# A change to a kernel

A Trainium2 kernel in raw Bass. Each change is traced through the code before it is run; then its result is given, and at the end why.

## The inputs

From the reference program:

~~~python
D_MODEL = 1024
BATCH = 1
SEQ = 256
DEPTH = 1
CHUNK = 64
RET_HEADS = 4
RET_DK = 128
RET_DV = 256
RET_QK_WIDTH = RET_HEADS * RET_DK
RET_V_WIDTH = RET_HEADS * RET_DV
LRU_WIDTH = 1024
LRU_BLOCKS = 4
LRU_BLOCK = LRU_WIDTH // LRU_BLOCKS
LRU_CONV = 4
LRU_C = 8.0
LRU_MIN_RAD = 0.9
LRU_MAX_RAD = 0.999
D_FF = 3 * D_MODEL
FFN_CONV = 3
ROPE_BASE = 10000.0
RMS_EPS = 1e-6
GN_EPS = 1e-6
IN_SIZES = (RET_QK_WIDTH, RET_QK_WIDTH, RET_V_WIDTH, RET_V_WIDTH,
            LRU_WIDTH, LRU_WIDTH, D_MODEL, D_MODEL)
D_IN = sum(IN_SIZES)
SPLIT_POINTS = tuple(sum(IN_SIZES[:i + 1]) for i in range(len(IN_SIZES) - 1))
DEPTH_2 = 2
D_MIX = D_MODEL
GLA_HEADS = 4
GLA_DV = 64
GLA_DK = GLA_DV // 2
GLA_GATE_RANK = 16
GLA_TAU = 16.0
GLA_CHUNK = 64
CONV_CH = D_MIX // 4
CONV_WIDTH = 31
SWA_Q_HEADS = 8
SWA_KV_HEADS = 2
SWA_HEAD_DIM = 64
SWA_WINDOW = 128
SWA_BLOCK = 128
D_FF_2 = 2816
LN_EPS = 1e-5
_drawn_inputs = setup_inputs
def setup_inputs(seed=0):
    out = dict(first_inputs(seed))
    for name, value in second_inputs(seed + 1).items():
        if name != "x":
            out[name + "_2"] = value
    return out
def setup_inputs(seed=0):
    import zlib
    import numpy as np
    out = dict(_drawn_inputs(seed))
    spreads = {}
    factors = {'merge_gate_b': 8.0,
     'ret_gn_w': 4.042,
     'lru_b_r': 52.164,
     'lru_b_i': 29.375,
     'ffn_conv_b': 2.881,
     'conv_ln_b_2': 3.617,
     'lru_conv_b': 3.187,
     'norm2_w': 2.786}
    for name, (base, spread) in spreads.items():
        noise = np.random.default_rng([zlib.crc32(name.encode()), seed]).standard_normal(out[name].shape)
        drawn = base * np.exp(spread * noise) if base else spread * noise
        out[name] = __import__('jax').numpy.asarray(drawn.astype(out[name].dtype))
    for name, factor in factors.items():
        out[name] = (out[name] * factor).astype(out[name].dtype)
    return out
~~~

## The kernel

This version passes the check below. Parts that the changes do not touch are left out, as marked.

~~~python
from contextlib import ExitStack
import numpy as np
import concourse.bass as bass
from concourse import mybir
F32 = mybir.dt.float32
F32R = mybir.dt.float32r
I32 = mybir.dt.int32
U8 = mybir.dt.uint8
ACT = mybir.ActivationFunctionType
ALU = mybir.AluOpType
AX = mybir.AxisListType.X
P = 128
T = 256
TT = T // P
D = 1024
KT = D // P
UC = 256
FT = UC // P
NS = 3
# ... lines 20 to 22 left out
LAYERS = 2
SWH, SWD = 8, 64
# ... lines 25 to 27 left out
LEV = 8
# ... lines 29 to 40 left out
U1_END = U1_DOWN + 12
UL_DOWN = NF2
UL_MIX = NF2 + 12
UL_WOUT = UL_MIX + 9
UL_UP_B = UL_WOUT + 4
UL = UL_UP_B + NF2 + 12
# ... lines 47 to 53 left out
G1_END = G1_UP + NF1
GL = 9
NG = NF2 // 2
# ... lines 57 to 63 stand in the diff
WIDE_ORDER = ((0, 0), (1, 0), (0, 1), (1, 1))
# ... lines 65 to 71 stand in the diff
def tail_passes(units):
    both, last = units[:-HELD], units[-HELD:]
    return [(c, t) for c in both for t in range(TT)] + [(c, t) for t in range(TT) for c in last]
# ... lines 75 to 90 left out
DONE, USED = pass_counts()
# ... lines 92 to 102 left out
def tables():
# ... lines 104 to 116 left out
        after = (a[:, None] > mid[None, :]) & (a[:, None] <= a[None, :])
        before = (a[:, None] > a[None, :]) & (a[:, None] <= mid[None, :])
# ... lines 119 to 125 left out
    alibi = np.where((d >= 0) & (d < P), -d, -1e30)
# ... lines 127 to 132 left out
    names, at, parts = {}, 0, []
# ... lines 134 to 138 left out
    return names, np.concatenate(parts, axis=1), near.transpose(1, 0, 2).reshape(P, -1).astype(np.float32)
# ... lines 140 to 142 left out
def after(eng, s, n, e=0):
# ... lines 144 to 147 left out
def build(nc, io, out):
    with ExitStack() as ctx:
        def sb(name, shape, dt=F32, scope=ctx):
            return scope.enter_context(nc.sbuf_tensor(name, shape, dt))
        def sem(name):
            return ctx.enter_context(nc.semaphore(name))
# ... lines 154 to 161 left out
        raw = [sb(f"raw{s}", [P, KT, UC]) for s in range(NS)]
        w_hi = [sb(f"w_hi{s}", [P, KT, UC], F32R) for s in range(NS)]
        w_lo = [sb(f"w_lo{s}", [P, KT, UC], F32R) for s in range(NS)]
        keep = sb("keep", [P, NKEEP])
        def const(name):
            return keep[:, COLS[name][0]:COLS[name][1]]
        ident, means, headsel = const("ident"), const("means"), const("headsel")
# ... lines 169 to 173 left out
        var4, rs4 = sb("var4", [P, 4]), sb("rs4", [P, 4])
        r_sq = sb("r_sq", [P, 2])
        rb = sb("rb", [P, T])
# ... lines 177 to 180 left out
        sink_row = sb("sink_row", [1, LAYERS * 16])
        sinks = sb("sinks", [P, LAYERS, 16])
# ... lines 183 to 205 left out
        th, hb, ab = (sb(n, [P, m, T], scope=ff) for n, m in (("th", NS), ("hb", 4), ("ab", NS)))
        gu = sb("gu", [P, NS, 2, T], scope=ff)
        ff.close()
        m2 = ExitStack()
        ek = sb("ek", [P, 2, TT, LEV, P], scope=m2)
        qg, kg = sb("qg", [P, T], scope=m2), sb("kg", [P, T], scope=m2)
        vg = sb("vg", [P, TT, 256], scope=m2)
        s_gla = sb("s_gla", [P, TT, GH, P], scope=m2)
# ... lines 214 to 233 stand in the diff
        psm = ctx.enter_context(nc.psum_tensor("psm", [P, 4, 512], F32))
        ps7 = ctx.enter_context(nc.psum_tensor("ps7", [P, 512], F32))
        raw_loaded = [sem(f"raw_loaded{s}") for s in range(NS)]
        w_hi_ready, w_split, unit_used = sem("w_hi_ready"), sem("w_split"), sem("unit_used")
        rg_done, group_evac = sem("rg_done"), sem("group_evac")
        psm_full, psm_free, ps7_full, ps7_free, stat_full = (sem(n) for n in (
            "psm_full", "psm_free", "ps7_full", "ps7_free", "stat_full"))
# ... lines 241 to 263 left out
        near_done, og_sq, yc_ready, yc_sq, silu_in, silu_th, glu_th, gr_th = (sem(n) for n in (
            "near_done", "og_sq", "yc_ready", "yc_sq", "silu_in", "silu_th", "glu_th", "gr_th"))
        up_ready, tap_product, dve_tap, ring_sum, ss_ready, ss_exp, p_ready = (sem(n) for n in (
# ... lines 267 to 286 left out
        RING_SUMS = len(RING_TAPS) - 1
        def x_count(i, t, h):
            return 4 * i + 2 * t + h + 1
        def pair2(bank):
            return bank.rearrange("p (a b) -> p a b", a=2)
        block = ctx.enter_context(nc.Block())
        @block.sync
        def _(sp):
            def fill(c, halves):
                s = c % NS
                if c >= NS:
                    sp.wait_ge(w_split, c - NS + 1)
# ... lines 299 to 317 left out
            cols = [at + UC * i for at, m in ((0, 2), (512, 2), (1024, 4), (3072, 4), (4096, 4), (2048, 4))
# ... lines 319 to 357 left out
            for l in range(LAYERS):
# ... lines 359 to 374 left out
                sp.wait_ge(psm_full, PSM_1 + PSM_L * l + PSM_CROSS + 1)
# ... lines 376 to 383 left out
        def _(pool):
# ... lines 385 to 400 left out
            def power_heads(n):
                done["head"] += 1
                pool.wait_ge(var8_ready, done["head"])
# ... lines 404 to 409 left out
            for l in range(LAYERS):
                tile_roots(True, True)
                g_mix = G1_END + GL * l
# ... lines 413 to 425 stand in the diff
                        if k > 1:
# ... lines 427 to 434 stand in the diff
                    nc.gpsimd.tensor_tensor(
# ... lines 436 to 446 stand in the diff
                tile_roots(True, True)
                tile_roots(True, l < LAYERS - 1)
        @block.scalar
        def _(act):
# ... lines 451 to 456 left out
            def link(ins):
                count["chain"] += 1
                ins.then_inc(act_chain, 1)
                act.wait_ge(act_chain, count["chain"])
            def loads(c):
                return 32 * (c // NS + 1 + sum(q <= c and q % NS == c % NS for q in QUERY_UNITS))
            def hi(c):
# ... lines 464 to 467 left out
                if c >= NS:
                    act.wait_ge(unit_used, USED[c - NS])
                n = 16 if c in GATE_UNITS else UC
                nc.scalar.activation(w_hi[s][:, :, 0:n], raw[s][:, :, 0:n], ACT.Copy).then_inc(w_hi_ready, 1)
            def norm_hi():
                for k in range(KT):
                    count["normed"] += 1
                    act.wait_ge(normed, count["normed"])
                    nc.scalar.activation(a_hi[:, k, :], hn[:, k, :], ACT.Copy).then_inc(a_hi_ready, 1)
            def y_square(c, t, n, scale, ready=None):
                act.wait_ge(*(ready or (unit_used, DONE[c, t])))
# ... lines 479 to 494 left out
            def turned_hi(i, t, group, col):
                for h in range(2):
                    act.wait_ge(xt_full, x_count(i, t, h))
                    for k in range(4 * h, 4 * h + 4):
                        at = k % 4 * P
                        ins = nc.scalar.activation(a_hi[:, k, t * P:t * P + P], xt_bank(t, h)[:, at:at + P], ACT.Identity,
                                                   scale=vecs[:, group, col + k:col + k + 1])
                    ins.then_inc(a_hi_ready, 1)
            def operand_hi(dst, src, ready, used=0):
                act.wait_ge(*ready)
                if used:
                    act.wait_ge(unit_used, USED[used - 1])
                nc.scalar.activation(dst, src, ACT.Copy).then_inc(op_hi_ready, 1)
# ... lines 508 to 512 left out
            act.dma_start(sink_row[:, :], io["sink_row"]).then_inc(small_loaded, 16)
# ... lines 514 to 523 left out
            for u in range(4):
                hi(u + 2)
                act.wait_ge(unit_used, USED[u])
                for half in range(2):
                    to, of = 64 * half, 64 * (1 - half)
                    nc.scalar.activation(qk_sw[to:to + 64, 2 * u:2 * u + 2, :], pair2(stream[u % 3][of:of + 64, :]),
                                         ACT.Copy).then_inc(swapped, 1)
# ... lines 531 to 534 left out
            nc.scalar.activation(sin2[:, :], ang[:, 0, :], ACT.Sin, scale=const("sgn")).then_inc(trig_ready, 1)
# ... lines 536 to 544 left out
            for k in range(KT):
                nc.scalar.activation(xc[:, k, :], xl[:, k, 3:3 + T], ACT.Identity,
                                     bias=vecs[:, 0, V1["lconv_b"] + k:V1["lconv_b"] + k + 1],
                                     scale=vecs[:, 0, V1["lconv_w"] + 24 + k:V1["lconv_w"] + 25 + k]).then_inc(lru_conv0, 1)
# ... lines 549 to 553 left out
            for n in range(4):
# ... lines 555 to 557 left out
                nc.scalar.activation(g_ret[:, 2 * n:2 * n + 2, :], pair2(stream[u % 3][:, :]), ACT.Tanh,
                                     scale=0.5).then_inc(act_gate, 1)
# ... lines 560 to 617 left out
            def hidden_hi(j):
                act.wait_ge(group_evac, G1_UP + j + 1)
                nc.scalar.activation(h_hi[:, j, :], hb[:, j % 3, :], ACT.Copy).then_inc(h_hi_ready, 1)
            def gelu_tanh(j):
                act.wait_ge(cube_ready, j + 1)
                nc.scalar.activation(th[:, j % 3, :], cub[:, j % 3, :], ACT.Tanh, scale=SQ2PI * GELU_C).then_inc(th_ready, 1)
            for j in range(NF1):
                act.wait_ge(unit_used, USED[U1_UP + j])
                nc.scalar.activation(cg[:, j % 3, :], stream[(G1_UP + j) % 3][:, 0:T], ACT.Identity,
                                     bias=vecs[:, 1, V1B["fconv_b"] + j:V1B["fconv_b"] + j + 1],
                                     scale=vecs[:, 1, V1B["fconv_w"] + 2 * NF1 + j:V1B["fconv_w"] + 2 * NF1 + j + 1]
# ... lines 629 to 633 left out
                nc.scalar.activation(cub[:, j % 3, :], cg[:, j % 3, :], ACT.Square).then_inc(csq_ready, 1)
# ... lines 635 to 653 left out
            def ffn(c0, f):
                def pair_hi(g):
                    act.wait_ge(ht_full, NG * f + g + 1)
                    nc.scalar.activation(h_hi[:, 2 * g:2 * g + 2, :], pair2(h_bank(g)), ACT.Copy).then_inc(h_hi_ready, 1)
                for j in range(NF2):
                    g = j // 2
                    if j % 2:
                        for t in range(TT):
                            act.wait_ge(unit_used, DONE[c0 + j, t])
                            act.wait_ge(rstd_ready, root_count(norm_of(f), False, t))
                            nc.scalar.activation(th_t[:, 2 * (g % 2) + t, :], up_bank(g, t)[:, 0:UC], ACT.Tanh,
                                                 scale=rs4[:, 2 + t:3 + t]).then_inc(th_ready, 1)
# ... lines 666 to 678 left out
            def between(i, last, scale, group=None, col=None, next_scale=None):
# ... lines 680 to 684 left out
                y_square(last, 1, 1, scale)
                if group is not None:
                    x_square(i, 0, next_scale)
                hi(last + 3)
                if group is not None:
                    turned_hi(i, 1, group, col)
# ... lines 691 to 697 stand in the diff
                made = {"n": 0}
                def products(to):
                    act.wait_ge(up_ready, l + 1)
                    for n in range(made["n"], to):
                        tap, slot = RING_TAPS[n], RING_SLOTS[n]
                        earlier = [q for q in range(n) if RING_SLOTS[q] == slot]
                        if earlier:
                            act.wait_ge(ring_sum, RING_SUMS * l + ring_sum_of(earlier[-1]))
                        for f in range(2):
                            at = VL["conv_w"] + 2 * tap + f
                            ins = nc.scalar.activation(ring[slot][:, f, :], up[:, f, tap:tap + T], ACT.Identity,
                                                       scale=vecs[:, 2 + l, at:at + 1])
                        ins.then_inc(tap_product, 1)
# ... lines 711 to 720 stand in the diff
                    ins.then_inc(ss_exp, 1)
                def turned_probabilities(b, banks):
                    act.wait_ge(pt_full, 2 * l + b + 1)
                    for m, at in enumerate((8 * b, 8 * b + 4, 2 * SWH + 4 * b)):
                        ins = nc.scalar.activation(pt[:, at:at + 4, :], banks[m].rearrange("p (n i) -> p n i", n=4), ACT.Copy)
                    ins.then_inc(pt_free, 1)
                hi(cm + 3)
                act.wait_ge(ps7_full, ps70 + PS7_Z + 1)
                link(nc.scalar.activation(lg[:, 0, :], ps7[:, 0:T], ACT.Abs))
                link(nc.scalar.activation(lg[:, 0, :], lg[:, 0, :], ACT.Exp, scale=-1.0))
                nc.scalar.activation(lg[:, 0, :], lg[:, 0, :], ACT.Ln, bias=one[:, 0:1]).then_inc(ez_ready, 1)
                hi(cm + 4)
                act.wait_ge(lev_ready, l + 1)
                for t in range(TT):
                    for m in range(2):
                        ins = nc.scalar.activation(ek[:, 0, t, 4 * m:4 * m + 4, :],
                                                   psm[:, 2 * t + m, :].rearrange("p (n i) -> p n i", n=4), ACT.Exp)
                    ins.then_inc(e_ready, 1)
                hi(cm + 5)
# ... lines 740 to 768 stand in the diff
                act.wait_ge(silu_in, l + 1)
                nc.scalar.activation(th2[:, :, :], yc[:, :, :], ACT.Tanh).then_inc(silu_th, 1)
                operand_hi(b_hi[:, 2:4, :], hn[:, 2:4, :], op(op0 + 2))
# ... lines 772 to 789 left out
        def _(dve):
# ... lines 791 to 797 left out
            def link(ins):
                after(dve, dve_chain, mark(ins), chain["e"])
            def lo(c):
                if c >= TOTAL_UNITS:
                    return
# ... lines 803 to 810 stand in the diff
                count["op_lo"] += 1
                dve.wait_ge(op_hi_ready, count["op_lo"])
                V.tensor_tensor(dst, src, hi_part.bitcast(F32), ALU.subtract).then_inc(op_split, 1)
            def inv_rms(p7):
                dve.wait_ge(ps7_full, p7 + 1)
                V.tensor_copy(rb[:, :], ps7[:, T:2 * T]).then_inc(ps7_free, 1)
                dve.wait_ge(ps7_free, p7 + 1)
            def normalise(group, col):
                def lo_tile(k):
                    dve.wait_ge(a_hi_ready, k + 1)
                    V.tensor_tensor(a_lo[:, k, :], hn[:, k, :], a_hi[:, k, :].bitcast(F32),
                                    ALU.subtract).then_inc(a_split, 1)
                for k in range(KT):
                    V.scalar_tensor_tensor(out=hn[:, k, :], in0=psm[:, k // 2, k % 2 * T:k % 2 * T + T],
                                           scalar=vecs[:, group, col + k:col + k + 1],
                                           in1=rb[:, :], op0=ALU.mult, op1=ALU.mult).then_inc(normed, 1)
# ... lines 827 to 830 left out
            def turned_lo(i, t, group, col):
                for h in range(2):
                    dve.wait_ge(a_hi_ready, KT + x_count(i, t, h))
                    for k in range(4 * h, 4 * h + 4):
                        at, tok = k % 4 * P, slice(t * P, t * P + P)
                        V.scalar_tensor_tensor(out=a_lo[:, k, tok], in0=xt_bank(t, h)[:, at:at + P],
                                               scalar=vecs[:, group, col + k:col + k + 1],
                                               in1=a_hi[:, k, tok].bitcast(F32), op0=ALU.mult,
                                               op1=ALU.subtract).then_inc(a_split, 1)
# ... lines 840 to 846 left out
            def add_half(c, t, n):
                dve.wait_ge(unit_used, DONE[c, t])
# ... lines 849 to 894 left out
            for u in range(4):
                lo(u + 2)
                dve.wait_ge(swapped, 2 * u + 2)
                V.tensor_copy(qk_raw[:, 2 * u:2 * u + 2, :], pair2(stream[u % 3][:, :])).then_inc(group_evac, 1)
# ... lines 899 to 1094 left out
            for j in range(NF1):
# ... lines 1096 to 1099 left out
                bank, c = stream[(G1_UP + j) % 3], cg[:, j % 3, :]
# ... lines 1101 to 1144 left out
            def ffn(c0, f, i):
# ... lines 1146 to 1152 left out
                def pair_lo(g):
                    dve.wait_ge(h_hi_ready, NF1 + NG * f + g + 1)
                    V.tensor_tensor(h_lo[:, 2 * g:2 * g + 2, :], pair2(h_bank(g)), h_hi[:, 2 * g:2 * g + 2, :].bitcast(F32),
                                    ALU.subtract).then_inc(h_split, 1)
# ... lines 1157 to 1195 left out
            for l in range(LAYERS):
                c0, g0 = U1_END + UL * l, G1_END + GL * l
                psm0, ps70, st0 = PSM_1 + PSM_L * l, PS7_1 + PS7_L * l, ST_1 + ST_L * l
# ... lines 1199 to 1201 left out
                cm, gm = c0 + UL_MIX, g0
                at = ffn(c0, 2 * l, N_L + 3 * l)
                between(N_L + 3 * l, cm - 1, at, group, 16, RMS_EPS)
                def bank(n):
                    return stream[(gm + n) % 3]
                def conv(n, to):
                    dve.wait_ge(up_ready, l + 1)
                    for n in range(n, to):
                        tap = DVE_TAPS[n]
                        if n:
                            dve.wait_ge(dve_tap, len(DVE_TAPS) * l + n)
                        for f in range(2):
                            x, w = up[:, f, tap:tap + T], vec("conv_w", 2 * tap + f)
                            if n == 0:
                                ins = V.tensor_scalar(yc[:, f, :], x, w, vec("conv_b", f), ALU.mult, ALU.add)
                            else:
                                ins = V.scalar_tensor_tensor(out=yc[:, f, :], in0=x, scalar=w, in1=yc[:, f, :],
                                                             op0=ALU.mult, op1=ALU.add)
                        ins.then_inc(dve_tap, 1)
                def gla_scores(t):
                    dve.wait_ge(zeroed, 2 * l + 1)
                    dve.wait_ge(psm_full, psm0 + PSM_GLA + t + 1)
                    V.tensor_copy(s_gla[0:64, t, :, 64:P], psm[0:64, :, 0:64])
                    for level in range(1, LEV):
                        ins = V.copy_predicated(s_gla[:, t, :, 0:64], masks[:, level - 1:level, :].broadcast_to([P, GH, 64]),
                                                psm[:, :, 64 * level:64 * level + 64])
                        if level < LEV - 1:
                            link(ins)
                    ins.then_inc(psm_free, 1)
                def window_scores(b):
# ... lines 1232 to 1239 stand in the diff
                def read_pair(n, dst, scale):
                    dve.wait_ge(unit_used, USED[cm + n])
                    V.scalar_tensor_tensor(out=dst, in0=pair2(bank(n)[:, :]), scalar=scale, in1=over2(rb[:, :]),
# ... lines 1243 to 1257 stand in the diff
                                    mx_half(3, b).rearrange("p (n o) -> p n o", o=1).broadcast_to([P, 8, P]),
                                    ALU.mult).then_inc(p_ready, 1)
                inv_rms(ps70 + PS7_RB)
# ... lines 1261 to 1266 stand in the diff
                dve.wait_ge(unit_used, USED[cm + 1])
# ... lines 1268 to 1273 stand in the diff
                    dve.wait_ge(e_ready, TT * l + t + 1)
                    V.tensor_tensor(qe[:, t, :, :], ek[:, 0, t, :, :],
                                    qg[:, t * P:t * P + P].rearrange("p (o i) -> p o i", o=1).broadcast_to([P, LEV, P]),
                                    ALU.mult).then_inc(qe_ready, 1)
                lo(cm + 5)
                read_pair(3, th2[:, :, :], 1.0)
                dve.wait_ge(zeroed, 2 * l + 2)
                dve.wait_ge(group_evac, gm + 3)
# ... lines 1282 to 1317 stand in the diff
                V.scalar_tensor_tensor(out=gr[:, :, :], in0=th2[:, :, :], scalar=1.0, in1=gr[:, :, :],
                                       op0=ALU.add, op1=ALU.mult).then_inc(gate_ready, 1)
                dve.wait_ge(ps7_full, ps70 + PS7_GBC + 1)
                for f in range(2):
                    ins = V.scalar_tensor_tensor(out=og[:, f, :], in0=og[:, f, :], scalar=vec("gla_g", f),
                                                 in1=ps7[:, f * T:f * T + T], op0=ALU.mult, op1=ALU.mult)
                ins.then_inc(ps7_free, 1)
                dve.wait_ge(ps7_free, ps70 + PS7_GBC + 1)
# ... lines 1326 to 1337 stand in the diff
                dve.wait_ge(ring_sum, RING_SUMS * (l + 1))
                V.tensor_tensor(yc[:, :, :], yc[:, :, :], y_pool, ALU.add).then_inc(yc_ready, 1)
                dve.wait_ge(conv_full, 2 * l + 1)
                dve.wait_ge(yc_ready, l + 1)
                V.tensor_tensor(yc[:, :, :], yc[:, :, :], over2(cbank[:, T:2 * T]), ALU.subtract).then_inc(centred, 1)
                dve.wait_ge(stat_full, st0 + ST_CVAR + 1)
                V.tensor_scalar(var2[:, :], cbank[:, 0:2], LN_EPS, None, ALU.add).then_inc(centred_var, 1)
                lo(cm + 12)
# ... lines 1346 to 1380 left out
        def _(pe):
            passed = {"n": 0}
            def mm(dst, lhs, rhs, start, stop):
                return nc.tensor.matmul(dst, lhs, rhs, start=start, stop=stop, skip_group_check=True)
            def split_unit(c):
                pe.wait_ge(w_split, c + 1)
            def end_pass(ins, c, t=0):
                passed["n"] += 1
                assert DONE[c, t] == passed["n"], (c, t)
                ins.then_inc(unit_used, 1)
# ... lines 1391 to 1404 left out
            def token_major(s, dst, col, width, at, begin, tiles=range(TT)):
                for t in tiles:
                    to = dst[:, at + t * width:at + t * width + width]
                    tok = slice(t * P, t * P + P)
                    for k in range(KT):
                        w = slice(col, col + width)
                        mm(to, a_hi[:, k, tok], w_hi[s][:, k, w], begin and t == 0 and k == 0, False)
                        mm(to, a_lo[:, k, tok], w_hi[s][:, k, w], False, False)
                        ins = mm(to, a_hi[:, k, tok], w_lo[s][:, k, w], False, t == TT - 1 and k == KT - 1)
                return ins
# ... lines 1415 to 1426 left out
            def deep_pass(c, t, hi_t, lo_t, ks, first, last, ready, between):
# ... lines 1428 to 1430 left out
                for n in range(2):
                    cols = slice(512 * n, 512 * n + 512)
# ... lines 1433 to 1564 left out
            def down(c0, nf, split, f, next_turn):
                for c, t in tail_passes(range(c0, c0 + 12)):
# ... lines 1567 to 1570 left out
                    wide_pass(c, t, y_bank(t, n), h_hi, h_lo, range(4 * kg, min(4 * kg + 4, nf)), first, last,
                              lambda k: pe.wait_ge(h_split, split(k)))
# ... lines 1573 to 1597 left out
            for l in range(LAYERS):
                c0, g0 = U1_END + UL * l, G1_END + GL * l
                psm0, ps70 = PSM_1 + PSM_L * l, PS7_1 + PS7_L * l
# ... lines 1601 to 1603 left out
                cm, gm = c0 + UL_MIX, g0
                def bank(n):
                    return stream[(gm + n) % 3]
                def psm_ready(n):
                    pe.wait_ge(psm_free, psm0 + n)
                def cols(tile, n):
                    return tile[:, n * P:n * P + P]
                def head(tile, h):
                    return tile[GDK * h:GDK * h + GDK]
                def gla_scores(t):
# ... lines 1614 to 1627 left out
                    ins.then_inc(psm_full, 1)
                def window_scores(b):
                    psm_ready(PSM_SWA + b)
                    pe.wait_ge(e_ready, TT * (l + 1))
                    pe.wait_ge(group_evac, gm + 6 + b)
                    for n in range(4):
                        half, j = n % 2, 2 * b + n // 2
                        part = slice(SWD * half, SWD * half + SWD)
                        mm(psm[:, n, 0:T], qs[part, j, P:T], ks[part, :], True, False)
                        ins = mm(psm[:, n, T:384], qs[part, j, 0:P], ks[part, 0:P], False, True)
                    ins.then_inc(psm_full, 1)
                def probabilities(b, banks):
# ... lines 1640 to 1646 stand in the diff
                    return slice(GDV * (h % 2), GDV * (h % 2) + GDV), T * (h // 2), slice(GDV * h, GDV * h + GDV)
                def unit(u):
                    split_unit(cm + u)
                    bank_free(gm + u)
                def first_half(u, ready=None):
                    feature_major((cm + u) % NS, bank(u), BOTH[0:1], a_hi, a_lo, True, False, ready=ready)
                def second_half(u):
                    end_pass(feature_major((cm + u) % NS, bank(u), BOTH[1:2], a_hi, a_lo, False, True), cm + u)
# ... lines 1655 to 1661 left out
                pe.wait_ge(group_evac, gm + 1)
                pe.wait_ge(ps7_free, ps70 + PS7_Z)
                for t in range(TT):
                    ins = mm(cols(ps7, t), cols(glr_t[0:17, :], t), w2aug[:, l, :], t == 0, t == 1)
                ins.then_inc(ps7_full, 1)
# ... lines 1667 to 1669 left out
                pe.wait_ge(ps7_free, ps70 + PS7_Z + 1)
# ... lines 1671 to 1673 left out
                for t in range(TT):
                    g_t = cols(lg[:, 1, :], t)
                    mm(psm[:, 2 * t, :], g_t, lev[:, 0:4 * P], True, True)
                    mm(psm[:, 2 * t + 1, 0:3 * P], g_t, lev[:, 4 * P:7 * P], True, False)
                    ins = mm(psm[:, 2 * t + 1, 3 * P:4 * P], g_t, cols(lev, 7 + t), False, True)
                ins.then_inc(lev_ready, 1)
                second_half(2)
                unit(3)
                first_half(3)
                second_half(3)
# ... lines 1684 to 1694 stand in the diff
                ins.then_inc(psm_full, 1)
                unit(6)
                first_half(6)
                window_scores(0)
                second_half(6)
                unit(7)
                token_major((cm + 7) % NS, bank(7), 0, 256, 0, True, (0,))
# ... lines 1702 to 1705 left out
                pe.wait_ge(group_evac, gm + 8)
                pe.wait_ge(ps7_free, ps70 + PS7_PV)
# ... lines 1708 to 1720 left out
                ins.then_inc(ps7_full, 1)
                psm_ready(PSM_L)
                probabilities(0, [psm[:, m, :] for m in range(3)])
                def window_out():
                    for h in range(SWH):
                        f, part = h // 2, slice(SWD * (h % 2), SWD * (h % 2) + SWD)
                        half, j = h // 4, h % 4
                        slot = 4 * (j // 2) + 2 * (j % 2) + half
# ... lines 1729 to 1737 left out
                pe.wait_ge(og_sq, l + 1)
                pe.wait_ge(ps7_free, ps70 + PS7_GBC)
# ... lines 1740 to 1752 left out
                ins.then_inc(ps7_full, 1)
                pe.wait_ge(group_evac, gm + 9)
# ... lines 1755 to 1782 left out
def kernel(**inputs):
# ... lines 1784 to 1801 left out
    gate2 = np.concatenate([np.asarray(inputs["gla_w_gate2_2"]), np.asarray(inputs["gla_b_gate_2"])[:, None]], axis=1)
    sink = np.asarray(inputs["swa_sinks_2"]).reshape(LAYERS, 2, 2, 2).transpose(0, 2, 3, 1).reshape(LAYERS, 1, 8)
# ... lines 1804 to 1810 stand in the diff
        sent[name] = np.ascontiguousarray(inputs[name])
    nc = bacc.Bacc("TRN2", target_bir_lowering=False, num_devices=1)
# ... lines 1813 to 1818 left out
~~~

## The check

Each version is built for the chip and then run in the instruction-level simulator with its race detector on. The run must end, and the outputs must be finite and agree with the reference within bounds. A version can fail by a data race, a semaphore race, a deadlock, NaN or inf, wrong values, a read of memory that it has not written, or a refusal by the build. The simulator fills memory that was never written with NaN and refuses most reads of bytes that still belong to an earlier tile.

## Change 1, to the kernel above

~~~diff
--- before.py
+++ after.py
@@ -57,7 +57,7 @@
 PSM_SC, PSM_O, PSM_MEAN, PSM_VAR, PSM_1 = range(5)
 (PSM_GLA, PSM_CROSS, PSM_SWA, PSM_L) = (0, 2, 3, 5)
 PS7_N0, PS7_SINK, PS7_1 = range(3)
-(PS7_RB, PS7_Z, PS7_PV, PS7_GBC, PS7_L) = range(5)
+(PS7_RB, PS7_Z, PS7_V, PS7_PV, PS7_GBC, PS7_L) = range(6)
 ST_RMEAN, ST_RVAR, ST_1 = range(3)
 (ST_GLA, ST_CVAR, ST_L) = range(3)
 DOWN_KG = ((0, 1, 2, 3, 4, 5), (5, 0, 1, 2, 3, 4))
@@ -65,7 +65,7 @@
 MIX_ROWS = (0, 2, 3, 1)
 HELD = 3
 GATE_UNITS = [U1_END + UL * l + UL_MIX for l in range(LAYERS)]
-DVE_TAPS = (3, 7, 11, 15, 19, 23, 27)
+DVE_TAPS = (2, 5, 8, 11, 14, 17, 20, 23, 26, 29)
 RING_TAPS = tuple(tap for tap in range(TAPS) if tap not in DVE_TAPS)
 RING_SLOTS = tuple(n % 10 if n < 14 else (1, 5, 8, 9)[n % 4] for n in range(len(RING_TAPS)))
 LAST_SHARED = max(n for n, s in enumerate(RING_SLOTS) if s not in (1, 5, 8, 9))
@@ -214,20 +214,22 @@
         s_cross = sb("s_cross", [P, GH, P], scope=m2)
         pt = sb("pt", [P, 24, P], scope=m2)
         vs = sb("vs", [P, TT, P], scope=m2)
-        ss = sb("ss", [P, SWH, 384], scope=m2)
+        ss = sb("ss", [P, SWH, 3 * (P + 1)], scope=m2)
         mx = sb("mx", [P, 4, 16], scope=m2)
         up = sb("up", [P, 2, T + TAPS - 1], scope=m2)
         yc, yc_ring = (sb(n, [P, 2, T], scope=m2) for n in ("yc", "yc_ring"))
         gr, og, th2, sq2 = (sb(n, [P, 2, T], scope=m2) for n in ("gr", "og", "th2", "sq2"))
         m2.close()
         cg, cub = gu[:, :, 0, :], gu[:, :, 1, :]
+        def keys(slot, n):
+            return ss[:, slot, n * (P + 1):n * (P + 1) + P]
         def mx_half(row, b):
             return mx[:, row, 8 * b:8 * b + 8]
         th_t = gu[:, :, :, :].rearrange("p s a n -> p (s a) n")
         qe = sq[:, :, :].rearrange("p (t a) (b i) -> p t (a b) i", t=TT, b=2)
-        lg, qs, ca, ks = (pt[:, a:a + 2 * n, :].rearrange("p (n b) i -> p n (b i)", b=2)
-                          for a, n in ((0, 5), (10, 4), (18, 2), (22, 1)))
-        ks = ks[:, 0, :]
+        lg, qs, ca = (pt[:, a:a + 2 * n, :].rearrange("p (n b) i -> p n (b i)", b=2)
+                      for a, n in ((0, 5), (10, 4), (18, 2)))
+        ks, v_t = sq2[:, 0, :], sq2[:, 1, :]
         y_pool = hn[:, 4:6, :]
         ring = [*(even[:, n] for n in range(RING)), *(odd[:, n] for n in range(RING)), yc_ring[:, :, :], hn[:, 6:8, :]]
         stream = [ctx.enter_context(nc.psum_tensor(f"stream{n}", [P, 512], F32)) for n in range(3)]
@@ -413,13 +415,6 @@
                 pool.wait_ge(group_evac, g_mix + 1)
                 nc.gpsimd.memset(s_gla[:, :, :, 0:64], 0.0).then_inc(zeroed, 1)
                 nc.gpsimd.memset(up[:, :, 0:TAPS - 1], 0.0).then_inc(zeroed, 1)
-                cm = U1_END + UL * l + UL_MIX
-                def split(c):
-                    s = c % NS
-                    pool.wait_ge(w_hi_ready, c + 1)
-                    pool.wait_ge(w_split, c)
-                    nc.gpsimd.tensor_tensor(w_lo[s][:, :, :], raw[s][:, :, :], w_hi[s][:, :, :].bitcast(F32),
-                                            ALU.subtract).then_inc(w_split, 1)
                 def ring_sums(first, to):
                     for k in range(first, to + 1):
                         pool.wait_ge(tap_product, len(RING_TAPS) * l + k + 1)
@@ -427,8 +422,6 @@
                             pool.wait_ge(ring_sum, RING_SUMS * l + k - 1)
                         nc.gpsimd.tensor_tensor(y_pool, ring[RING_SLOTS[0]] if k == 1 else y_pool, ring[RING_SLOTS[k]],
                                                 ALU.add).then_inc(ring_sum, 1)
-                split(cm + 3)
-                split(cm + 4)
                 for t in range(TT):
                     pool.wait_ge(group_evac, g_mix + 2)
                     pool.wait_ge(e_ready, TT * l + t + 1)
@@ -436,11 +429,9 @@
                         ek[:, 1, t], ek[:, 0, t],
                         kg[:, t * P:t * P + P].rearrange("p (o i) -> p o i", o=1).broadcast_to([P, LEV, P]),
                         ALU.mult).then_inc(ke_ready, 1)
-                split(cm + 6)
-                ring_sums(1, 16)
-                split(cm + 9)
+                ring_sums(1, 17)
                 power_heads(8)
-                ring_sums(17, RING_SUMS)
+                ring_sums(18, RING_SUMS)
                 pool.wait_ge(centred_var, l + 1)
                 nc.gpsimd.tensor_tensor(rstd2[:, :], var2[:, :], mhalf[:, 0:1].broadcast_to([P, 2]),
                                         ALU.pow).then_inc(conv_rstd, 1)
@@ -691,7 +682,7 @@
                     x_square(i, 1, next_scale)
             for l in range(LAYERS):
                 c0, g0 = U1_END + UL * l, G1_END + GL * l
-                ps70, op0 = PS7_1 + PS7_L * l, 7 + 2 * l
+                psm0, ps70, op0 = PSM_1 + PSM_L * l, PS7_1 + PS7_L * l, 7 + 2 * l
                 ffn(c0, 2 * l)
                 cm, gm = c0 + UL_MIX, g0
                 between(N_L + 3 * l, cm - 1, 1 / 16, 2 + l, 16, 1 / 32)
@@ -711,10 +702,9 @@
                     made["n"] = to
                 def softmax_rows(b):
                     for n in range(8):
-                        yield 8 * b + n, ss[:, 4 * b + n % 4, 0:T] if n < 4 else ss[:, 4 * b + n % 4, T:384]
+                        yield 8 * b + n, ss[:, 4 * b + n % 4, 0:2 * P + 1] if n < 4 else ss[:, 4 * b + n % 4, 2 * P + 1:]
                 def exponentials(b):
                     act.wait_ge(ss_ready, 2 * l + b + 1)
-                    nc.scalar.activation(mx_half(2, b), mx_half(2, b), ACT.Exp)
                     for n, scores in softmax_rows(b):
                         ins = nc.scalar.activation(scores, scores, ACT.Exp, bias=mx[:, 3, n:n + 1],
                                                    accum_out=mx[:, 0, n:n + 1])
@@ -740,29 +730,39 @@
                 act.wait_ge(group_evac, gm + 4)
                 nc.scalar.activation(th2[:, :, :], th2[:, :, :], ACT.Tanh, scale=0.5).then_inc(glu_th, 1)
                 hi(cm + 6)
-                products(4)
+                products(5)
                 hi(cm + 7)
-                products(8)
+                products(9)
+                act.wait_ge(ps7_full, ps70 + PS7_V + 1)
+                nc.scalar.activation(vs[:, :, :], ps7[:, 0:T].rearrange("p (t n) -> p t n", t=TT), ACT.Copy).then_inc(ps7_free, 1)
+                act.wait_ge(psm_full, psm0 + PSM_CROSS + 1)
+                nc.scalar.activation(s_cross[:, :, :], psm[:, :, 0:P], ACT.Copy).then_inc(psm_free, 1)
                 hi(cm + 8)
                 products(17)
                 exponentials(0)
+                act.wait_ge(unit_used, USED[cm + 7])
+                act.wait_ge(group_evac, gm + 7)
+                for t in range(TT):
+                    ins = nc.scalar.activation(vg[:, t, :], stream[(gm + 7) % 3][:, t * T:t * T + T], ACT.Identity,
+                                               scale=rs4[:, 2 + t:3 + t])
+                ins.then_inc(group_evac, 1)
                 hi(cm + 9)
                 products(19)
                 exponentials(1)
-                act.wait_ge(ps7_free, ps70 + PS7_PV + 1)
-                nc.scalar.activation(sq2[:, :, :], og[:, :, :], ACT.Square).then_inc(og_sq, 1)
+                act.wait_ge(ps7_full, ps70 + PS7_PV + 1)
+                nc.scalar.activation(sq2[:, :, :], pair2(ps7[:, :]), ACT.Square).then_inc(og_sq, 1)
+                nc.scalar.activation(og[:, :, :], pair2(ps7[:, :]), ACT.Copy).then_inc(ps7_free, 1)
                 turned_probabilities(0, [psm[:, m, :] for m in range(3)])
                 hi(cm + 10)
                 turned_probabilities(1, [psm[:, 3, :], stream[2][:, :], stream[0][:, :]])
                 act.wait_ge(group_evac, gm + 9)
                 nc.scalar.activation(th2[:, :, :], gr[:, :, :], ACT.Tanh, scale=0.5).then_inc(gr_th, 1)
-                products(20)
+                products(len(RING_TAPS))
                 hi(cm + 11)
                 act.wait_ge(ring_sum, RING_SUMS * l + ring_sum_of(LAST_SHARED))
                 operand_hi(b_hi[:, 0:2, :], hn[:, 0:2, :], op(op0 + 1))
                 for m in range(2):
                     operand_hi(b_hi[:, 4 + 2 * m:6 + 2 * m, :].rearrange("p f n -> p (f n)"), stream[m][:, :], (pv_full, l + 1))
-                products(len(RING_TAPS))
                 act.wait_ge(centred, l + 1)
                 nc.scalar.activation(th2[:, :, :], yc[:, :, :], ACT.Square).then_inc(yc_sq, 1)
                 hi(cm + 12)
@@ -803,8 +803,6 @@
                 s = c % NS
                 dve.wait_ge(w_hi_ready, c + 1)
                 n = 16 if c in GATE_UNITS else UC
-                if any(c - n in GATE_UNITS for n in (5, 7, 10)):
-                    dve.wait_ge(w_split, c)
                 V.tensor_tensor(w_lo[s][:, :, 0:n], raw[s][:, :, 0:n], w_hi[s][:, :, 0:n].bitcast(F32),
                                 ALU.subtract).then_inc(w_split, 1)
             def operand_lo(dst, src, hi_part):
@@ -1232,8 +1230,10 @@
                     dve.wait_ge(psm_full, psm0 + PSM_SWA + b + 1)
                     for n in range(4):
                         head = (n % 2) * 4 + 2 * b + n // 2
-                        ins = V.scalar_tensor_tensor(out=ss[:, 4 * b + n, :], in0=const("alibi"), scalar=2.0 ** -(head + 1),
-                                                     in1=psm[:, n, 0:384], op0=ALU.mult, op1=ALU.add)
+                        ins = V.scalar_tensor_tensor(
+                            out=ss[:, 4 * b + n, :].rearrange("p (n i) -> p n i", n=3)[:, :, 0:P],
+                            in0=const("alibi").rearrange("p (n i) -> p n i", n=3), scalar=2.0 ** -(head + 1),
+                            in1=psm[:, n, 0:384].rearrange("p (n i) -> p n i", n=3), op0=ALU.mult, op1=ALU.add)
                     ins.then_inc(psm_free, 1)
                 def over2(ap):
                     return ap.rearrange("p (o n) -> p o n", o=1).broadcast_to([P, 2, T])
@@ -1243,15 +1243,16 @@
                                            op0=ALU.mult, op1=ALU.mult).then_inc(group_evac, 1)
                 def softmax_shift(b):
                     dve.wait_ge(psm_free, psm0 + PSM_SWA + b + 1)
-                    V.tensor_reduce(mx[:, 0, 8 * b:8 * b + 4], ss[:, 4 * b:4 * b + 4, 0:T], AX, ALU.max)
-                    link(V.tensor_reduce(mx[:, 0, 8 * b + 4:8 * b + 8], ss[:, 4 * b:4 * b + 4, T:384], AX, ALU.max))
-                    sink = sinks[:, l, 8 * b:8 * b + 8]
-                    link(V.tensor_tensor(mx_half(1, b), mx_half(0, b), sink, ALU.max))
-                    V.tensor_tensor(mx_half(2, b), sink, mx_half(1, b), ALU.subtract)
-                    V.tensor_scalar(mx_half(3, b), mx_half(1, b), -1.0, None, ALU.mult).then_inc(ss_ready, 1)
+                    V.tensor_reduce(mx[:, 0, 8 * b:8 * b + 4], ss[:, 4 * b:4 * b + 4, 0:2 * P + 1], AX, ALU.max)
+                    link(V.tensor_reduce(mx[:, 0, 8 * b + 4:8 * b + 8], ss[:, 4 * b:4 * b + 4, 2 * P + 1:], AX, ALU.max))
+                    V.tensor_scalar(mx_half(3, b), mx_half(0, b), -1.0, None, ALU.mult).then_inc(ss_ready, 1)
+                def sink_columns():
+                    for n in range(2):
+                        ins = V.tensor_copy(ss[:, :, P + n * (P + 1):P + n * (P + 1) + 1],
+                                            sinks[:, l, 0:SWH].rearrange("p (s o) -> p s o", o=1))
+                    link(ins)
                 def softmax_scale(b):
                     dve.wait_ge(ss_exp, 2 * l + b + 1)
-                    link(V.tensor_tensor(mx_half(0, b), mx_half(0, b), mx_half(2, b), ALU.add))
                     link(V.reciprocal(mx_half(3, b), mx_half(0, b)))
                     dve.wait_ge(ke_ready, TT * (l + 1))
                     V.tensor_tensor(ek[:, 0, b, :, :], ident.rearrange("p (o i) -> p o i", o=1).broadcast_to([P, 8, P]),
@@ -1261,6 +1262,7 @@
                 dve.wait_ge(pool_init, 4)
                 dve.wait_ge(unit_used, USED[cm])
                 V.tensor_tensor(glr_t[0:16, :], bank(0)[0:16, 0:T], rb[0:16, :], ALU.mult).then_inc(group_evac, 1)
+                lo(cm + 3)
                 dve.wait_ge(ez_ready, l + 1)
                 V.scalar_tensor_tensor(out=lg[:, 1, :], in0=ps7[:, 0:T], scalar=0.0, in1=lg[:, 0, :],
                                        op0=ALU.min, op1=ALU.subtract).then_inc(ps7_free, 1)
@@ -1268,6 +1270,8 @@
                 V.scalar_tensor_tensor(out=qg[:, :], in0=bank(1)[:, 0:T], scalar=GDK ** -0.5, in1=rb[:, :],
                                        op0=ALU.mult, op1=ALU.mult)
                 V.tensor_tensor(kg[:, :], bank(1)[:, T:2 * T], rb[:, :], ALU.mult).then_inc(group_evac, 1)
+                sink_columns()
+                lo(cm + 4)
                 read_pair(2, ca[:, :, :], 0.5)
                 for t in range(TT):
                     dve.wait_ge(group_evac, gm + 2)
@@ -1282,36 +1286,28 @@
                 dve.wait_ge(glu_th, l + 1)
                 V.scalar_tensor_tensor(out=up[:, :, TAPS - 1:TAPS - 1 + T], in0=th2[:, :, :], scalar=1.0,
                                        in1=ca[:, :, :], op0=ALU.add, op1=ALU.mult).then_inc(up_ready, 1)
+                lo(cm + 6)
                 gla_scores(0)
-                dve.wait_ge(unit_used, USED[cm + 4])
-                V.tensor_tensor(ks[:, :], bank(4)[:, 0:T], rb[:, :], ALU.mult)
-                for t in range(TT):
-                    ins = V.tensor_scalar(vs[:, t, :], bank(4)[:, T + t * P:T + t * P + P], rs4[:, 2 + t:3 + t], None, ALU.mult)
-                ins.then_inc(group_evac, 1)
+                read_pair(4, sq2[:, :, :], 1.0)
                 gla_scores(1)
                 lo(cm + 7)
                 read_pair(5, qs[:, 0:2, :], SWD ** -0.5)
-                dve.wait_ge(psm_full, psm0 + PSM_CROSS + 1)
-                V.tensor_copy(s_cross[:, :, :], psm[:, :, 0:P]).then_inc(psm_free, 1)
                 lo(cm + 8)
                 window_scores(0)
                 softmax_shift(0)
                 read_pair(6, qs[:, 2:4, :], SWD ** -0.5)
+                conv(0, 2)
                 window_scores(1)
                 softmax_shift(1)
-                dve.wait_ge(unit_used, USED[cm + 7])
-                for t in range(TT):
-                    ins = V.tensor_scalar(vg[:, t, :], bank(7)[:, t * T:t * T + T], rs4[:, 2 + t:3 + t], None, ALU.mult)
-                ins.then_inc(group_evac, 1)
                 softmax_scale(0)
-                conv(0, 1)
-                dve.wait_ge(ps7_full, ps70 + PS7_PV + 1)
-                V.tensor_copy(og[:, :, :], pair2(ps7[:, :])).then_inc(ps7_free, 1)
+                lo(cm + 9)
+                conv(2, 4)
+                dve.wait_ge(group_evac, gm + 8)
                 read_pair(8, gr[:, :, :], 1.0)
                 softmax_scale(1)
                 dve.wait_ge(stat_full, st0 + ST_GLA + 1)
                 V.tensor_scalar(var8[:, :], ps7[:, 0:8], RMS_EPS, None, ALU.add).then_inc(var8_ready, 1)
-                conv(1, 4)
+                conv(4, 6)
                 lo(cm + 10)
                 dve.wait_ge(group_evac, gm + 9)
                 dve.wait_ge(gr_th, l + 1)
@@ -1326,12 +1322,12 @@
                 dve.wait_ge(gate_ready, l + 1)
                 V.scalar_tensor_tensor(out=hn[:, 0:2, :], in0=og[:, :, :], scalar=0.5, in1=gr[:, :, :],
                                        op0=ALU.mult, op1=ALU.mult).then_inc(op_ready, 1)
-                conv(4, 6)
+                conv(6, 8)
                 operand_lo(b_lo[:, 0:2, :], hn[:, 0:2, :], b_hi[:, 0:2, :])
                 for m in range(2):
                     operand_lo(b_lo[:, 4 + 2 * m:6 + 2 * m, :].rearrange("p f n -> p (f n)"), stream[m][:, :],
                                b_hi[:, 4 + 2 * m:6 + 2 * m, :].rearrange("p f n -> p (f n)"))
-                conv(6, 7)
+                conv(8, 10)
                 lo(cm + 11)
                 cbank = stream[2]
                 dve.wait_ge(dve_tap, len(DVE_TAPS) * (l + 1))
@@ -1640,7 +1636,7 @@
                     pe.wait_ge(p_ready, 2 * l + b + 1)
                     for n in range(12):
                         slot, key, at = (n // 2, n % 2, n // 2) if n < 8 else (n - 8, 2, n - 4)
-                        ins = mm(cols(banks[n // 4], n % 4), cols(ss[:, 4 * b + slot, :], key), ek[:, 0, b, at, :],
+                        ins = mm(cols(banks[n // 4], n % 4), keys(4 * b + slot, key), ek[:, 0, b, at, :],
                                  n % 4 == 0, n % 4 == 3)
                     ins.then_inc(pt_full, 1)
                 def value(h):
@@ -1684,11 +1680,16 @@
                 unit(4)
                 first_half(4)
                 gla_scores(0)
-                end_pass(token_major((cm + 4) % NS, bank(4), P, P, T, False), cm + 4)
+                second_half(4)
                 unit(5)
                 first_half(5)
                 gla_scores(1)
                 second_half(5)
+                pe.wait_ge(group_evac, gm + 5)
+                pe.wait_ge(ps7_free, ps70 + PS7_V)
+                for t in range(TT):
+                    ins = nc.tensor.transpose(cols(ps7, t), cols(v_t, t), ident)
+                ins.then_inc(ps7_full, 1)
                 psm_ready(PSM_CROSS)
                 for h in range(GH):
                     ins = mm(psm[:, h, 0:P], head(ek[:, 1, 0, LEV - 1, :], h), head(qe[:, 1, LEV - 1, :], h), True, True)
@@ -1804,7 +1805,7 @@
     sent = {
         "table": TABLE, "masks": MASKS, "vec_rows": vec_rows.reshape(P, -1),
         "gate2": np.ascontiguousarray(gate2.transpose(1, 0, 2)).reshape(17, -1),
-        "sink_row": np.ascontiguousarray(np.concatenate([sink[..., :4], sink[..., :4], sink[..., 4:], sink[..., 4:]], axis=-1)).reshape(1, -1),
+        "sink_row": np.ascontiguousarray(np.concatenate([sink, sink], axis=-1)).reshape(1, -1),
     }
     for name in ("x", "positions", "w_in", "w_ret_o", "lru_w_r", "lru_w_i", "w_lru_o", "w_out", "ffn_w_up", "ffn_w_down",
                  "ffn_w_gate_2", "ffn_w_up_2", "ffn_w_down_2", "w_in_2", "w_out_2", "norm_f_w", "norm_g_2"):
~~~

### Trace

1. Hunks, in order:
   - PS7 gains stage `PS7_V`, so PV moves to 3, GBC to 4 and the per-layer count to 6.
   - `DVE_TAPS` goes from 7 to 10 taps.
   - `ss` rows go from 384 to 387 columns, with `keys()` added. `ks, v_t` become halves of `sq2`.
   - Pool loses four `split` calls, and its ring sums are recut as 1..17 and 18..end.
   - ACT gains `psm0`, new softmax row slices, and the evacuations of `vs`, `s_cross`, `vg` and `og`.
   - DVE `lo` loses its extra wait. `window_scores` writes into padded rows, and the softmax takes the sink as a column through `sink_columns`.
   - DVE evacuations and conv pieces move.
   - PE uses `keys`, makes unit 4 feature-major, and transposes `v_t` into `ps7`.
   - The host's `sink_row` order changes.

2. PS7 chain. Can the new stage break a count?
   - PE waits `ps7_free >= ps70 + 2` before the two transposes. That value is supplied by the RB release (ps70+1) and the Z release by `...op0=ALU.min, op1=ALU.subtract).then_inc(ps7_free, 1)` (ps70+2).
   - ACT waits `ps7_full >= ps70 + 3`, copies to `vs`, and raises `ps7_free` to ps70+3.
   - PV waits for `ps70 + PS7_PV` = ps70+3. ACT then reads it at `ps7_full >= ps70+4` and releases with the `og` copy to ps70+4, which GBC needs.
   - `var8` reads `ps7[:, 0:8]` under `stat_full`, whose matmul follows `og_sq`.
   - The counts agree.

3. Weight splits. Every `w_split` increment from cm+3 on now has to come from DVE, in order.
   - The DVE program shows `lo(cm + 3)`, `lo(cm + 4)`, `lo(cm + 5)`, `lo(cm + 6)`, then 7, 8, 9, 10, 11, 12.
   - With a single issuer, the dropped `dve.wait_ge(w_split, c)` has no second writer left to order against. Nothing is missing.

4. `group_evac` order. ACT now issues the eighth increment, for `vg`.
   - It is preceded by `act.wait_ge(group_evac, gm + 7)`, and DVE's ninth by `dve.wait_ge(group_evac, gm + 8)`. The order is therefore fixed.
   - For a cycle: ACT's `vg` follows `exponentials(0)`, which needs `ss_ready` from `softmax_shift(0)`. DVE reaches `read_pair(6)` and `softmax_shift(1)` without needing `vg`.
   - DVE then waits for `ss_exp` and, later, `vg`, both ahead of anything ACT needs from those later DVE lines. No cycle appears.

5. Ring.
   - There are 31−10 = 21 ring taps and 20 sums. Slots for n = 14..20 are 8, 9, 1, 5, 8, 9, 1.
   - `products(17)` makes n = 10..16; the tap at n=16 reuses slot 1 after sum 11. `products(19)` makes n=17 (slot 5 after n=5) and n=18 (slot 8 after sum 14).
   - Pool's `ring_sums(1, 17)` needs `tap_product` 18, which `products(19)` supplies. Sums 18..20 follow `power_heads`, and n=20 needs only sum 16.
   - DVE conv pieces 0-2, 2-4, 4-6, 6-8, 8-10 cover all 10 taps. The ring closes.

6. `ks` and `v_t` in `sq2`.
   - `read_pair(4, sq2[:, :, :], 1.0)` writes both halves before the fifth `group_evac`, which the transposes await. `window_scores` waits for gm+6+b.
   - ACT overwrites `sq2` with the Square only after `ps7_full` for PV, and after `exponentials(1)`, whose scores came from PE's second window product. The reuse is ordered.
   - The fp32 transposes write disjoint columns of one bank and nothing accumulates. The Trainium skill's PSUM page says a clear of the status bits leaves data alone, so the second transpose's clear costs nothing.

7. `s_cross` moves to ACT. It waits `psm_full >= psm0 + PSM_CROSS + 1` and increments `psm_free` once, and window scores wait `psm_ready(PSM_SWA + b)`. The number of releases is unchanged.

8. The padded rows of `ss`. Which of the 387 columns are written before they are read?
   - With `"p (n i) -> p n i", n=3`, i = 129, and `[:, :, 0:P]` writes columns 0..127, 129..256 and 258..385.
   - `sink_columns` runs `for n in range(2)` and writes `P + n * (P + 1)`. That is column 128 for n=0 and column 257 for n=1.
   - Column 386, the pad of the third block, is written by neither.

9. Who reads column 386?
   - The first query half reads `ss[..., 0:2 * P + 1]`, columns 0..256: 256 keys and one sink. That is complete.
   - The second half reads `ss[:, 4 * b:4 * b + 4, 2 * P + 1:]`, an open-ended slice over columns 257..386. That is 130 columns, while 128 keys plus one sink need 129.
   - So `V.tensor_reduce(mx[:, 0, 8 * b + 4:8 * b + 8], ...)` reads column 386 of each of its four slots, first at layer 0, b=0, slots 0..3.
   - `softmax_rows` yields the same `2 * P + 1:` slice for n = 4..7, so the Exp and its `accum_out` take it in as well.

10. Could some other line fill that column?
    - The printed Pool memsets cover `s_gla` and `up`. The old `ss` ended at column 383 and was wholly written by `window_scores`, so it needed no fill. No changed line writes the new column.
    - `m2` is a scope entered after `ff.close()`, so the bytes are either fresh or a leftover of an earlier buffer. Left-out lines could hold a fill, but none is printed.
    - The read at `softmax_shift(0)` is therefore of unwritten or foreign bytes. If not refused there, it would spoil the sum in `mx`, as NaN or as a stray value in the denominator.

11. Remaining places.
    - The new score operands are three dims per partition, one PSUM input with one SBUF input, which VectorE permits.
    - `keys(slot, n)` reads offsets 0, 129 and 258, which match the writes.
    - Slot 4b+n corresponds to sink index 4b+n on both halves.
    - `ss` grows by 96 bytes a partition; the total cannot be formed from the printed lines.

12. Weighing. Semaphores, splits, ring and PSUM releases trace through. The one certain fault is column 386 of `ss`, read on every schedule at the first `softmax_shift(0)` with no writer. The forecast is a refused read of never-written or leftover bytes; NaN from the fill ranks second, and wrong finite values third.

Verdict before the run: it reads memory that it has not written, or goes out of bounds (chance of passing: 6 in 100).

### Result

The version read memory that it had not written, or went out of bounds.

~~~text
RuntimeError: Attempt to read data for sbuf tensor ss (id: 71) accessed memory that's potentially conflicting with
  - h_lo (line 151, 
~~~

## Trying a fix

Steps 8 to 10 found this fault. The refused read of `ss` is likely that of column 386, whose bytes still belong to `h_lo`; the message is cut after "line 151". Both open-ended slices must stop at `3 * P + 2`, since filling the pad would count an extra term.

~~~diff
--- before.py
+++ after.py
@@ -703,5 +703,5 @@
                 def softmax_rows(b):
                     for n in range(8):
-                        yield 8 * b + n, ss[:, 4 * b + n % 4, 0:2 * P + 1] if n < 4 else ss[:, 4 * b + n % 4, 2 * P + 1:]
+                        yield 8 * b + n, ss[:, 4 * b + n % 4, 0:2 * P + 1] if n < 4 else ss[:, 4 * b + n % 4, 2 * P + 1:3 * P + 2]
                 def exponentials(b):
                     act.wait_ge(ss_ready, 2 * l + b + 1)
@@ -1245,5 +1245,5 @@
                     dve.wait_ge(psm_free, psm0 + PSM_SWA + b + 1)
                     V.tensor_reduce(mx[:, 0, 8 * b:8 * b + 4], ss[:, 4 * b:4 * b + 4, 0:2 * P + 1], AX, ALU.max)
-                    link(V.tensor_reduce(mx[:, 0, 8 * b + 4:8 * b + 8], ss[:, 4 * b:4 * b + 4, 2 * P + 1:], AX, ALU.max))
+                    link(V.tensor_reduce(mx[:, 0, 8 * b + 4:8 * b + 8], ss[:, 4 * b:4 * b + 4, 2 * P + 1:3 * P + 2], AX, ALU.max))
                     V.tensor_scalar(mx_half(3, b), mx_half(0, b), -1.0, None, ALU.mult).then_inc(ss_ready, 1)
                 def sink_columns():
~~~

The second half now reads columns 257 to 385, one sink and 128 keys, all written. The maximum, the Exp and its sum skip column 386, and no semaphore or allocation changes. Two risks remain: the simulator may judge a strided read by its whole span, which still encloses the pad, and a later fault may have been hidden behind this early stop. The traced counts make a pass the likelier outcome. Chance of passing: 82 in 100.

The patched version passed the check.

The run confirms that with both slices ended at column 385 the check passes (not run on a chip). The patch cures the fault and gives up no overlap and no part of the change. "filling the pad would count an extra term" holds only for some values: a pad of `-1e30`, rewritten each layer, adds zero after Exp, so "must stop" is too strong. The risk named for strided reads did not show.

## Why change 1 failed

The simulator refuses most reads of bytes that still belong to an earlier tile, and a padded row has data only where some line writes it. The first half comes from the check's text, the second from the code. Before the change rows had 384 columns, all written by `window_scores`.

A chip would be harmed (not run): the leftover passes through Exp into `accum_out`, adding a foreign term to the softmax denominator.

The trace in hindsight. The forecast was right and by the real cause: step 8 counted the writes, step 9 the open slice.

Steps 1, 5, 9, 10 and 11 hold a false detail, none of which touches the verdict. Step 5 says "`products(17)` makes n = 10..16"; the call before it is `products(9)`, which ends at n = 8, so `products(17)` makes 9..16. The closing of the ring is unaffected, because sum 17 still needs `tap_product` 18 from `products(19)`.

Step 1 puts the per-layer PS7 count at 6; `range(6)` makes `PS7_L` 5, up from 4, and the counts of step 2 hold with 5. Step 9 swaps the query halves: `mm(psm[:, n, 0:T], qs[part, j, P:T], ks[part, :], True, False)` puts queries 128–255 into the 256-key columns, so the open slice belongs to queries 0–127; the column count stands. Step 10 says "No changed line writes the new column"; the in-place `nc.scalar.activation(scores, scores, ACT.Exp, ...)` over the open slice writes column 386 too, but only after it and `softmax_shift` have read it, so it cannot serve as the fill. Step 11 speaks of three dims per partition; the view `p n i` has two besides the partition.

Step 10 left open whether a left-out fill existed and whether the bytes were fresh; the message shows bytes still held by an earlier tile. Step 5 relied on the left-out `ring_sum_of`, and step 11 left the space total open. The trace named no second fault, and the patched version, otherwise the same, passes.

To carry over. When a buffer's rows are padded and strided writes skip the pads, list the columns written before each read and compare them with every slice that reads the row, open-ended slices and the last pad above all.
